# A change to a kernel

A Trainium2 kernel in Tile. Each change is traced through the code before it is run; then its result is given, and at the end why.

## The inputs

From the reference program:

~~~python
D_MODEL = 2048
BATCH = 1
SEQ = 256
DEPTH = 1
MLA_HEADS = 8
Q_LORA = 512
KV_LORA = 512
QK_NOPE = 128
QK_ROPE = 64
V_DIM = 128
ROPE_THETA = 10000.0
Q_BLOCK = 128
DIL_HEADS = 8
DIL_DIM = 128
DIL_PATTERNS = ((128, 1), (512, 4), (2048, 16))
DIL_BLOCK = 64
N_BRANCH = 2
D_FF = -(-8 * D_MODEL // (3 * 256)) * 256
RMS_EPS = 1e-6
NEG_INF = -1e30
D_IN = Q_LORA + KV_LORA + QK_ROPE + 3 * DIL_HEADS * DIL_DIM + N_BRANCH * D_MODEL
kernel_name = "hybrid_mla_dilated_gated_encoder"
_drawn_inputs = setup_inputs
def setup_inputs(seed: int = 0) -> dict:
    key = jax.random.key(seed)
    ks = jax.random.split(key, 22)
    def dense(k, fan_in, fan_out):
        return jax.random.normal(k, (DEPTH, fan_in, fan_out), jnp.float32) * fan_in ** -0.5
    def gain(k, n):
        return 1.0 + 0.05 * jax.random.normal(k, (DEPTH, n), jnp.float32)
    return {
        "x": jax.random.normal(ks[0], (BATCH, SEQ, D_MODEL), jnp.float32),
        "g_mix": gain(ks[1], D_MODEL),
        "w_in": dense(ks[2], D_MODEL, D_IN),
        "b_gate": 0.02 * jax.random.normal(ks[3], (DEPTH, N_BRANCH * D_MODEL), jnp.float32),
        "g_cq": gain(ks[4], Q_LORA),
        "w_uq": dense(ks[5], Q_LORA, MLA_HEADS * (QK_NOPE + QK_ROPE)),
        "g_ckv": gain(ks[6], KV_LORA),
        "w_ukv": dense(ks[7], KV_LORA, MLA_HEADS * (QK_NOPE + V_DIM)),
        "g_q_nope": gain(ks[8], QK_NOPE),
        "g_q_rope": gain(ks[9], QK_ROPE),
        "g_k_nope": gain(ks[10], QK_NOPE),
        "g_k_rope": gain(ks[11], QK_ROPE),
        "g_q_dil": gain(ks[12], DIL_DIM),
        "g_k_dil": gain(ks[13], DIL_DIM),
        "w_o_mla": dense(ks[14], MLA_HEADS * V_DIM, D_MODEL),
        "w_o_dil": dense(ks[15], DIL_HEADS * DIL_DIM, D_MODEL),
        "w_o": dense(ks[16], D_MODEL, D_MODEL),
        "g_ffn": gain(ks[17], D_MODEL),
        "w_gate_up": dense(ks[18], D_MODEL, 2 * D_FF),
        "w_down": dense(ks[19], D_FF, D_MODEL),
    }
def setup_inputs(seed=0):
    import zlib
    import numpy as np
    out = dict(_drawn_inputs(seed))
    spreads = {}
    factors = {'g_mix': 3.71,
     'b_gate': 8.0,
     'g_cq': 8.0,
     'g_ckv': 8.0,
     'g_q_nope': 8.0,
     'g_q_rope': 8.0,
     'g_k_nope': 8.0,
     'g_k_rope': 8.0,
     'g_q_dil': 8.0,
     'g_k_dil': 8.0,
     'g_ffn': 7.393}
    for name, (base, spread) in spreads.items():
        noise = np.random.default_rng([zlib.crc32(name.encode()), seed]).standard_normal(out[name].shape)
        drawn = base * np.exp(spread * noise) if base else spread * noise
        out[name] = __import__('jax').numpy.asarray(drawn.astype(out[name].dtype))
    for name, factor in factors.items():
        out[name] = (out[name] * factor).astype(out[name].dtype)
    return out
~~~

## The kernel

This version passes the check below.

~~~python
import math
from collections import deque
from contextlib import ExitStack
import numpy as np
import concourse.bass as bass
import concourse.tile as tile
from concourse import mybir
from concourse._compat import with_exitstack
from concourse.masks import make_identity
F32 = mybir.dt.float32
F32R = mybir.dt.float32r
AF = mybir.ActivationFunctionType
ALU = mybir.AluOpType
AX = mybir.AxisListType
PSUM = bass.MemoryType.PSUM
P = 128
S = 256
NT = S // P
DM = 2048
KD = DM // P
QL = 512
KVL = 512
H = 8
NOPE = 128
ROPE = 64
DFF = 5632
EPS = 1e-6
NEG = -1e30
PATTERNS = ((128, 1), (512, 4), (2048, 16))
MLA_SCALE = (NOPE + ROPE) ** -0.5
DIL_SCALE = 128 ** -0.5
OFF_B = QL + KVL
OFF_GATE = OFF_B + ROPE + 3 * H * 128
CK = 4
AHEAD = 2
PARTS = ((0, 3), (3, 5), (5, 7), (7, 9), (9, 11))
NPAIR = KD // 2
FAST = (3, 5, 7)
class Job:
    def __init__(self, gen, after=()):
        self.gen, self.after, self.ready, self.done = gen, tuple(after), 0, False
    def runnable(self, step):
        return not self.done and self.ready <= step and all(a.done for a in self.after)
    def advance(self, step):
        try:
            gap = next(self.gen)
            self.ready = step + gap
        except StopIteration:
            self.done = True
    def finish(self, step):
        for a in self.after:
            a.finish(step)
        while not self.done:
            self.advance(step)
class Group:
    def __init__(self, w, c0, n, ks, lhs, evac, needs=None, sizes=None):
        self.w, self.c0, self.n, self.ks = w, c0, n, ks
        self.lhs, self.evac, self.needs = lhs, evac, needs or {}
        self.sizes = sizes
class Quad:
    def __init__(self, group, i):
        self.group, self.i, self.fast = group, i, i in FAST
        plain = [k for k in range(NPAIR) if k not in FAST]
        self.first, self.last_plain = i == plain[0], i == plain[-1]
        self.first_fast, self.last = i == FAST[0], i == FAST[-1]
class Flag:
    def __init__(self):
        self.done = False
    def finish(self, step):
        assert self.done
    def advance(self, step):
        pass
@with_exitstack
def layer_kernel(ctx: ExitStack, tc: tile.TileContext, a: dict, out: bass.AP):
    nc = tc.nc
    cp = ctx.enter_context(tc.tile_pool(name="cp", bufs=1))
    tp = ctx.enter_context(tc.tile_pool(name="tp", bufs=28))
    xp = ctx.enter_context(tc.tile_pool(name="xp", bufs=3))
    wp = ctx.enter_context(tc.tile_pool(name="wp", bufs=6))
    sp = ctx.enter_context(tc.tile_pool(name="sp", bufs=4))
    psm = ctx.enter_context(tc.tile_pool(name="psm", bufs=2, space=PSUM))
    pss = ctx.enter_context(tc.tile_pool(name="pss", bufs=2, space=PSUM))
    ctx.enter_context(tc.manual_schedule())
    def t4(shape, name, dt=F32):
        return tp.tile(shape, dt, name=name, tag="t4")
    def small(shape, name):
        return cp.tile(shape, F32, name=name)
    def w8(name):
        return wp.tile([P, 4, 512], F32R, name=name, tag="w8")
    held = {}
    spare = deque()
    def half_side(name):
        if not held:
            return side(name)[:, :512]
        spare.rotate(-1)
        return held["q"][spare[-1]]
    def hold_banks():
        for n in "AB":
            held[n] = psm.tile([P, NT, 512], F32, name=f"m{n}", tag="main")
        for n in "CD":
            held[n] = side(f"s{n}").rearrange("p (t n) -> p t n", t=NT)
        held["q"] = {m: held[n][:, i] for n, ms in (("A", (1, 6)), ("B", (7, 5)), ("C", (3, 2)), ("D", (4, 0)))
                     for i, m in enumerate(ms)}
        spare.extend((1, 6, 7, 5))
    def side(name):
        return pss.tile([P, 1024], F32, name=name, tag="side")
    def f32(ap):
        return ap.bitcast(F32)
    xd = a["x"][0].rearrange("(t p) d -> p t d", p=P)
    od = out[0].rearrange("(t p) d -> p t d", p=P)
    W = {n: a[n][0] for n in ("w_in", "w_uq", "w_ukv", "w_o_mla", "w_o_dil", "w_o", "w_gate_up", "w_down")}
    ident = small([P, P], "ident")
    make_identity(nc, ident)
    mhalf = small([P, 32], "mhalf")
    nc.gpsimd.memset(mhalf, -0.5)
    rows = [("g_cq", 4), ("g_ckv", 4), ("g_q_nope", 1), ("g_k_nope", 1), ("g_q_dil", 1), ("g_k_dil", 1), ("g_ffn", KD)]
    nrow = sum(n for _, n in rows)
    gmix_rows, grow = small([KD, P], "gmix_rows"), small([nrow, P], "grow")
    gmix, gcol = small([P, KD], "gmix"), small([P, nrow + 2], "gcol")
    gat, r0 = {}, 0
    for name, n in rows:
        gat[name] = r0
        r0 += n
    def load_rows():
        for name, n in rows:
            nc.gpsimd.dma_start(grow[gat[name]:gat[name] + n, :], a[name][0].rearrange("(k p) -> k p", p=P))
    xn = [t4([P, NT, 512], f"xn{c}") for c in range(4)]
    def load_x(lo, hi):
        nc.sync.dma_start(xn[lo // 512][:, :, lo % 512:(hi - 1) % 512 + 1], xd[:, :, lo:hi])
    nc.sync.dma_start(gmix_rows, a["g_mix"][0].rearrange("(k p) -> k p", p=P))
    load_x(0, 128)
    pg = side("pg")
    nc.tensor.transpose(pg[:, :KD], gmix_rows, ident[:KD, :KD])
    nc.scalar.copy(gmix, pg[:, :KD])
    gqk_mla, gqk_dil = gcol[:, nrow:nrow + 1], gcol[:, nrow + 1:nrow + 2]
    def job_gains():
        pg = side("pg2")
        nc.tensor.transpose(pg[:, :nrow], grow, ident[:nrow, :nrow])
        nc.scalar.copy(gcol[:, :nrow], pg[:, :nrow])
        nc.vector.tensor_mul(gqk_mla, gain("g_q_nope", 0), gain("g_k_nope", 0))
        nc.vector.tensor_mul(gqk_dil, gain("g_q_dil", 0), gain("g_k_dil", 0))
        return
        yield
    gains = Job(job_gains())
    def gain(name, k):
        if name == "g_mix":
            return gmix[:, k:k + 1]
        i = gat[name] + k
        return gcol[:, i:i + 1]
    def rstd_of(ss, d, name):
        n = math.prod(ss.shape[1:])
        v = small(list(ss.shape), name + "_v")
        r = small(list(ss.shape), name)
        nc.gpsimd.tensor_scalar(v, ss, 1.0 / d, EPS, op0=ALU.mult, op1=ALU.add)
        flat = (lambda z: z) if len(ss.shape) == 2 else (lambda z: z.rearrange("p a b -> p (a b)"))
        nc.gpsimd.tensor_tensor(flat(r), flat(v), mhalf[:, :n], op=ALU.pow)
        return r
    def split_evac(*parts):
        for hi, lo, ps, scale in parts:
            if scale is None:
                nc.scalar.copy(hi, ps)
            else:
                nc.scalar.activation(hi, ps, AF.Copy, scale=scale)
        for hi, lo, ps, scale in parts:
            if scale is None:
                nc.vector.tensor_sub(lo, ps, f32(hi))
            else:
                nc.vector.scalar_tensor_tensor(lo, ps, scale, f32(hi), op0=ALU.mult, op1=ALU.subtract)
    def split_pair(h, l, x):
        nc.scalar.copy(h, x)
        nc.vector.tensor_sub(l, x, f32(h))
    class Act:
        def __init__(self, name, nk):
            self.name, self.nk = name, nk
            self.h, self.l = {}, {}
        def tiles(self, q):
            if q not in self.h:
                self.h[q] = t4([P, 4, S], f"{self.name}h{q}", F32R)
                self.l[q] = t4([P, 4, S], f"{self.name}l{q}", F32R)
            return self.h[q], self.l[q]
        def __call__(self, k):
            return self.h[k // 4][:, k % 4, :], self.l[k // 4][:, k % 4, :]
    def transpose_in(act, k0, nk, src, gname=None):
        ps = side(f"tr_{act.name}{k0}").rearrange("p (k s) -> p k s", s=S)
        for k in range(nk):
            for t in range(NT):
                nc.tensor.transpose(ps[:, k, t * P:(t + 1) * P], src(t, k0 + k), ident)
        h, l = act.tiles(k0 // 4)
        o = k0 % 4
        if gname is None:
            split_evac((h[:, o:o + nk], l[:, o:o + nk], ps[:, :nk], None))
        else:
            split_evac(*((h[:, o + k], l[:, o + k], ps[:, k], gain(gname, k0 + k)) for k in range(nk)))
    xT = Act("xT", KD)
    def job_x(k0, nk):
        transpose_in(xT, k0, nk, lambda t, k: xn[k // 4][:, t, (k % 4) * P:(k % 4 + 1) * P], "g_mix")
        return
        yield
    xjobs, xjob_of = [], {}
    for k, nk in [(0, 1), (1, 1)] + [(k, 2) for k in range(2, KD, 2)]:
        xjobs.append(Job(job_x(k, nk)))
        for i in range(nk):
            xjob_of[k + i] = xjobs[-1]
    ssx = small([P, NT, 4], "ssx")
    st = {}
    def job_xstat():
        for c in range(4):
            sq = t4([P, NT, 512], f"sqx{c}")
            for t in range(NT):
                nc.scalar.activation(sq[:, t], xn[c][:, t], AF.Square, accum_out=ssx[:, t, c:c + 1])
            yield 2
        s2 = small([P, NT], "ssx2")
        nc.vector.tensor_reduce(s2, ssx, axis=AX.X, op=ALU.add)
        st["x"] = rstd_of(s2, DM, "rx")
    xstat = Job(job_xstat())
    jobs = deque()
    limited = deque()
    cT, latjob = {"cq": Act("cqT", 4), "ckv": Act("ckvT", 4)}, {}
    def job_lat(which, ps):
        c = t4([P, NT, 512], which)
        ss = small([P, NT], "ss" + which)
        sq = t4([P, NT, 512], "sq" + which)
        for t in range(NT):
            nc.vector.tensor_scalar_mul(c[:, t], ps[:, t], st["x"][:, t:t + 1])
            nc.scalar.activation(sq[:, t], c[:, t], AF.Square, accum_out=ss[:, t:t + 1])
        st[which] = rstd_of(ss, 512, "r" + which)
        yield 3
        transpose_in(cT[which], 0, 2, lambda t, k: c[:, t, k * P:(k + 1) * P], "g_" + which)
        yield 1
        transpose_in(cT[which], 2, 2, lambda t, k: c[:, t, k * P:(k + 1) * P], "g_" + which)
    def evac_lat(which):
        def evac(ps, step):
            latjob[which] = Job(job_lat(which, ps), [xstat, gains])
            latjob[which].ready = step + 2
            jobs.append(latjob[which])
        return evac
    pb = {}
    segs = (("kr", 0, ROPE), ("qd", ROPE, 1024), ("kd", ROPE + 1024, 1024), ("vd", ROPE + 2048, 1024))
    def seg_tile(n):
        if n not in pb:
            if n == "kr":
                st["kr_tile"] = small([P, NT, ROPE], "kr")
                pb[n] = [st["kr_tile"][:, t] for t in range(NT)]
            elif n == "vd":
                pb[n] = [[t4([P, 1024], f"{n}{t}{c}", F32R) for c in "hl"] for t in range(NT)]
            else:
                pb[n] = [t4([P, 1024], f"{n}{t}") for t in range(NT)]
        return pb[n]
    bdone = {}
    def evac_b(j):
        lo, hi = 448 * j, 448 * (j + 1)
        def evac(ps, step):
            for n, o, w in segs:
                b, e = max(lo, o), min(hi, o + w)
                if b < e:
                    dst = seg_tile(n)
                    rs = [(ps[:, t, b - lo:e - lo], st["x"][:, t:t + 1]) for t in range(NT)]
                    if n == "vd":
                        split_evac(*((dst[t][0][:, b - o:e - o], dst[t][1][:, b - o:e - o], *rs[t]) for t in range(NT)))
                    else:
                        for t, (src, r) in enumerate(rs):
                            nc.scalar.activation(dst[t][:, b - o:e - o], src, AF.Copy, scale=r)
                    if e == o + w:
                        bdone[n].done = True
        return evac
    for n in ("kr", "qd", "kd", "vd"):
        bdone[n] = Flag()
    mla = {}
    def evac_uq(p):
        def evac(ps, step):
            mla["qk", p] = t4([P, 2, NT, 2, NOPE], f"qk{p}")
            mla["r", p] = t4([P, 4, NT, 2, ROPE], f"aux{p}")
            v = ps[:, :, :384].rearrange("p t (h d) -> p t h d", h=2)
            for t in range(NT):
                r = st["cq"][:, t:t + 1]
                nc.scalar.activation(mla["qk", p][:, 0, t], v[:, t, :, :NOPE], AF.Copy, scale=r)
                nc.vector.tensor_scalar_mul(mla["r", p][:, 0, t], v[:, t, :, NOPE:], r)
        return evac
    def evac_ukv(p):
        def evac(ps, step):
            mla["v", p] = t4([P, 2, NT, 2, 128], f"v{p}", F32R)
            v = ps.rearrange("p t (h d) -> p t h d", h=2)
            rs = [st["ckv"][:, t:t + 1] for t in range(NT)]
            for t in range(NT):
                nc.scalar.activation(mla["qk", p][:, 1, t], v[:, t, :, :NOPE], AF.Copy, scale=rs[t])
            split_evac(*((mla["v", p][:, 0, t], mla["v", p][:, 1, t], v[:, t, :, NOPE:], rs[t]) for t in range(NT)))
            attn["mla", p].ready = step + 1
            limited.append(attn["mla", p])
        return evac
    cosd = small([P, NT, ROPE], "cosd")
    sind = small([P, NT, ROPE], "sind")
    gr = small([P, 2, ROPE], "gr")
    rt = small([P, 4, NT, ROPE], "rt")
    tab = {}
    def load_late():
        nc.sync.dma_start(cosd, a["cosd"].rearrange("(t p) d -> p t d", p=P))
        nc.sync.dma_start(sind, a["sind"].rearrange("(t p) d -> p t d", p=P))
        for i, n in enumerate(("g_q_rope", "g_k_rope")):
            src = a[n][0]
            nc.sync.dma_start(gr[:, i, :], bass.AP(tensor=src.tensor, offset=src.offset, ap=[[0, P], [1, ROPE]]))
            for m, tb in enumerate((cosd, sind)):
                nc.vector.tensor_mul(rt[:, 2 * i + m], tb, gr[:, i, None, :].to_broadcast([P, NT, ROPE]))
    def rope(x, A, B, nh, i):
        c = rt[:, 2 * i, :, None, :].to_broadcast([P, NT, nh, ROPE])
        s = rt[:, 2 * i + 1, :, None, :].to_broadcast([P, NT, nh, ROPE])
        nc.vector.tensor_mul(A, x, c)
        nc.vector.tensor_mul(B, x, s)
        h = ROPE // 2
        nc.vector.tensor_sub(x[..., :h], A[..., :h], B[..., h:])
        nc.vector.tensor_add(x[..., h:], B[..., :h], A[..., h:])
    krT = {}
    def job_prep_kr():
        kr = st["kr_tile"]
        ss = small([P, NT], "ss_kr")
        sq = small([P, NT, ROPE], "sq_kr")
        for t in range(NT):
            nc.scalar.activation(sq[:, t], kr[:, t], AF.Square, accum_out=ss[:, t:t + 1])
        r = rstd_of(ss, ROPE, "r_kr")
        yield 2
        aux = t4([P, 4, NT, 2, ROPE], "auxk")
        x = aux[:, 0, :, :1]
        for t in range(NT):
            nc.vector.tensor_scalar_mul(x[:, t, 0], kr[:, t], r[:, t:t + 1])
        rope(x, aux[:, 1, :, :1], aux[:, 2, :, :1], 1, 1)
        km = t4([P, NT, 2, 128], "krm")
        nc.gpsimd.memset(km, 0.0)
        nc.vector.tensor_copy(km[:, :, 0, :ROPE], x[:, :, 0])
        nc.vector.tensor_copy(km[:, :, 1, ROPE:], x[:, :, 0])
        yield 2
        ps = side("krps").rearrange("p (v s) -> p v s", s=S)
        for v in range(2):
            for t in range(NT):
                nc.tensor.transpose(ps[:, v, t * P:(t + 1) * P], km[:, t, v], ident)
        krT["h"] = cp.tile([P, 2, S], F32R, name="krTh")
        krT["l"] = cp.tile([P, 2, S], F32R, name="krTl")
        split_evac((krT["h"], krT["l"], ps[:, :2], None))
    prep = {"kr": Job(job_prep_kr(), [bdone["kr"]])}
    oT = {"mla": Act("oaT", H), "dil": Act("obT", H)}
    def mm3(ps, ah, al, bh, bl, first, last):
        nc.tensor.matmul(ps, ah, bh, start=first, stop=False)
        nc.tensor.matmul(ps, ah, bl, start=False, stop=False)
        nc.tensor.matmul(ps, al, bh, start=False, stop=last)
    def job_attn(kind, p):
        h0 = 2 * p
        nm = f"{kind}{p}"
        if kind == "mla":
            qk, aux = mla["qk", p], mla["r", p]
            ss, v, r = (small([P, 12], f"{nm}{c}") for c in ("ss", "vv", "rr"))
            sq = t4([P, 2, NT, 2, NOPE], nm + "sq")
            for c in range(2):
                nc.scalar.activation(sq[:, c], qk[:, c], AF.Square)
            nc.scalar.activation(aux[:, 1], aux[:, 0], AF.Square)
            nc.vector.tensor_reduce(ss[:, :8], sq.rearrange("p c t h d -> p (c t h) d"), axis=AX.X, op=ALU.add)
            nc.vector.tensor_reduce(ss[:, 8:], aux[:, 1].rearrange("p t h d -> p (t h) d"), axis=AX.X, op=ALU.add)
            for b, e, d in ((0, 8, NOPE), (8, 12, ROPE)):
                nc.gpsimd.tensor_scalar(v[:, b:e], ss[:, b:e], 1.0 / d, EPS, op0=ALU.mult, op1=ALU.add)
            nc.gpsimd.tensor_tensor(r, v, mhalf[:, :12], op=ALU.pow)
            yield 2
            z = qk.rearrange("p c t h d -> p (c t h) d")
            nc.vector.tensor_mul(z, z, r[:, :8, None].to_broadcast([P, 8, NOPE]))
            z = aux[:, 0].rearrange("p t h d -> p (t h) d")
            nc.vector.tensor_mul(z, z, r[:, 8:, None].to_broadcast([P, 4, ROPE]))
            rope(aux[:, 0], aux[:, 1], aux[:, 2], 2, 0)
            yield 2
            q, k = ([qk[:, c, t] for t in range(NT)] for c in range(2))
            g, sc = gqk_mla, MLA_SCALE
            vh, vl = ([mla["v", p][:, c, t] for t in range(NT)] for c in range(2))
        else:
            q, k = ([z.rearrange("p (h d) -> p h d", h=H)[:, h0:h0 + 2] for z in pb[n]] for n in ("qd", "kd"))
            vh, vl = ([pb["vd"][t][c].rearrange("p (h d) -> p h d", h=H)[:, h0:h0 + 2] for t in range(NT)]
                      for c in range(2))
            g = gqk_dil
        ps = side(nm + "qk").rearrange("p (c h s) -> p c h s", c=2, h=2)
        for c, z in enumerate((q, k)):
            for e in range(2):
                for t in range(NT):
                    nc.tensor.transpose(ps[:, c, e, t * P:(t + 1) * P], z[t][:, e], ident)
        qh, ql = t4([P, 2, 2, S], nm + "qkh", F32R), t4([P, 2, 2, S], nm + "qkl", F32R)
        split_evac((qh[:, 0], ql[:, 0], ps[:, 0], g), (qh[:, 1], ql[:, 1], ps[:, 1], None))
        yield 1
        if kind == "mla":
            pr = side(nm + "r")
            for t in range(NT):
                nc.tensor.transpose(pr[:, t * P:(t + 1) * P], aux[:, 0, t].rearrange("p h d -> p (h d)"), ident)
            rhl = sp.tile([P, 2, S], F32R, name=nm + "rhl", tag="rhl", bufs=2)
            split_evac((rhl[:, 0], rhl[:, 1], pr[:, :S], None))
        else:
            A = t4([P, 2, NT, S], nm + "A")
            for e in range(2):
                slope = 2.0 ** (-8.0 * (h0 + e + 1) / H)
                nc.vector.scalar_tensor_tensor(A[:, e], tab["t"][:, 0], -slope, tab["t"][:, 1],
                                               op0=ALU.mult, op1=ALU.add)
        yield 1
        ps = side(nm + "s").rearrange("p (h t s) -> p h t s", h=2, t=NT)
        for e in range(2):
            for t in range(NT):
                s = slice(t * P, (t + 1) * P)
                mm3(ps[:, e, t], qh[:, 0, e, s], ql[:, 0, e, s], qh[:, 1, e], ql[:, 1, e], True, kind != "mla")
                if kind == "mla":
                    mm3(ps[:, e, t], rhl[:, 0, s], rhl[:, 1, s], krT["h"][:, e], krT["l"][:, e], False, True)
        pr = t4([P, 4, S], nm + "p")
        sv = ps.rearrange("p h t s -> p (h t) s")
        mx = sp.tile([P, 4, 4], F32, name=nm + "mx", tag="mx")
        if kind == "mla":
            src, esc = sv, sc
        else:
            for e in range(2):
                for t in range(NT):
                    nc.vector.scalar_tensor_tensor(pr[:, 2 * e + t], sv[:, 2 * e + t], st["rqd"][:, t, h0 + e:h0 + e + 1],
                                                   A[:, e, t], op0=ALU.mult, op1=ALU.add)
            src, esc = pr, 1.0
        nc.vector.tensor_reduce(mx[:, 0], src, axis=AX.X, op=ALU.max)
        nc.vector.tensor_scalar_mul(mx[:, 1], mx[:, 0], -esc)
        yield 1
        for i in range(4):
            nc.scalar.activation(pr[:, i], src[:, i], AF.Exp, bias=mx[:, 1, i:i + 1], scale=esc,
                                 accum_out=mx[:, 2, i:i + 1])
        yield 1
        nc.vector.reciprocal(mx[:, 3], mx[:, 2])
        nc.vector.tensor_mul(pr, pr, mx[:, 3, :, None].to_broadcast([P, 4, S]))
        yield 2
        ps = side(nm + "pt").rearrange("p (h c s) -> p h c s", h=2, c=2)
        for e in range(2):
            for c in range(2):
                for t in range(NT):
                    nc.tensor.transpose(ps[:, e, c, t * P:(t + 1) * P], pr[:, 2 * e + t, c * P:(c + 1) * P], ident)
        th, tl = t4([P, 2, 2, S], nm + "th", F32R), t4([P, 2, 2, S], nm + "tl", F32R)
        split_evac((th, tl, ps, None))
        yield 2
        ps = side(nm + "o").rearrange("p (h s) -> p h s", s=S)
        for e in range(2):
            for c in range(2):
                mm3(ps[:, e], vh[c][:, e], vl[c][:, e], th[:, e, c], tl[:, e, c], c == 0, c == 1)
        oh, ol = oT[kind].tiles(p // 2)
        o = (p % 2) * 2
        split_evac((oh[:, o:o + 2], ol[:, o:o + 2], ps[:, :2], None))
    def job_prep_dil(n):
        z = [t.rearrange("p (h d) -> p h d", h=H) for t in pb[n]]
        ss = small([P, NT, H], "ss_" + n)
        for t in range(NT):
            sq = t4([P, H, 128], f"sq_{n}{t}")
            nc.scalar.activation(sq, z[t], AF.Square)
            nc.vector.tensor_reduce(ss[:, t], sq, axis=AX.X, op=ALU.add)
            yield 1
        r = rstd_of(ss, 128, "r_" + n)
        yield 2
        if n == "qd":
            st["rqd"] = small([P, NT, H], "rqd")
            nc.vector.tensor_scalar_mul(st["rqd"], r, DIL_SCALE)
        else:
            for t in range(NT):
                nc.vector.tensor_mul(z[t], z[t], r[:, t, :, None].to_broadcast([P, H, 128]))
                yield 1
    for n in ("qd", "kd"):
        prep[n] = Job(job_prep_dil(n), [bdone[n]])
    attn = {}
    for p in range(4):
        attn["mla", p] = Job(job_attn("mla", p), [prep["kr"], gains])
        attn["dil", p] = Job(job_attn("dil", p), [prep["qd"], prep["kd"], bdone["vd"]])
    g0, tj, mT, gbias = {}, {}, Act("mT", KD), {}
    mjobs = {}
    def load_bias(c):
        b = sp.tile([P, 512], F32, name=f"bias{c}", tag="bias", bufs=2)
        src = a["b_gate"][0]
        nc.sync.dma_start(b, bass.AP(tensor=src.tensor, offset=src.offset + c * 512, ap=[[0, P], [1, 512]]))
        gbias[c] = b
    def gate_evac(ps, c, name):
        z = t4([P, NT, 512], name)
        for t in range(NT):
            nc.vector.scalar_tensor_tensor(z[:, t], ps[:, t], st["x"][:, t:t + 1], gbias[c], op0=ALU.mult, op1=ALU.add)
        return z
    def evac_g0(j):
        def evac(ps, step):
            g0[j] = gate_evac(ps, j, f"g0_{j}")
        return evac
    def evac_ya(j):
        def evac(ps, step):
            nc.scalar.activation(g0[j], g0[j], AF.Sigmoid)
            nc.vector.tensor_mul(g0[j], ps, g0[j])
        return evac
    def evac_g1(j):
        def evac(ps, step):
            tj[j] = gate_evac(ps, 4 + j, f"g1_{j}")
            nc.scalar.activation(tj[j], tj[j], AF.Sigmoid)
        return evac
    def evac_yb(j):
        def evac(ps, step):
            nc.vector.tensor_mul(tj[j], ps, tj[j])
            nc.vector.tensor_add(tj[j], tj[j], g0[j])
            def job():
                transpose_in(mT, 4 * j, 4, lambda t, k: tj[j][:, t, (k % 4) * P:(k % 4 + 1) * P])
                return
                yield
            mjobs[j] = Job(job())
            mjobs[j].ready = step + 2
            jobs.append(mjobs[j])
        return evac
    x1, hP, hjobs, xres = {}, {}, {}, {}
    ss2 = small([P, NT, 4], "ss2")
    def load_xres(j):
        xres[j] = t4([P, NT, 512], f"xres{j}")
        nc.sync.dma_start(xres[j], xd[:, :, j * 512:(j + 1) * 512])
    hq = {}
    def job_h(i):
        ps = half_side(f"tr_h{i}").rearrange("p (k s) -> p k s", s=S)
        for k in range(2):
            f = 2 * i + k
            for t in range(NT):
                nc.tensor.transpose(ps[:, k, t * P:(t + 1) * P], x1[f // 4][:, t, (f % 4) * P:(f % 4 + 1) * P], ident)
        g = [gain("g_ffn", 2 * i + k) for k in range(2)]
        if i not in FAST:
            hP[i] = t4([P, 2, 2, S], f"hP{i}", F32R)
            split_evac(*((hP[i][:, 0, k], hP[i][:, 1, k], ps[:, k], g[k]) for k in range(2)))
        else:
            v, l, h = t4([P, 8, P], f"hs{i}"), t4([P, 7, P], f"hsl{i}", F32R), t4([P, 7, P], f"hsh{i}", F32R)
            nc.scalar.activation(v[:, 0:8:7], ps[:, 0].rearrange("p (t s) -> p t s", t=NT), AF.Copy, scale=g[0])
            nc.scalar.activation(v[:, 1:3], ps[:, 1].rearrange("p (t s) -> p t s", t=NT), AF.Copy, scale=g[1])
            nc.vector.tensor_sub(v[:, 3], v[:, 7], v[:, 2])
            nc.vector.tensor_sub(v[:, 4], v[:, 7], v[:, 0])
            nc.vector.tensor_sub(v[:, 5], v[:, 0], v[:, 3])
            nc.vector.tensor_sub(v[:, 6], v[:, 1], v[:, 5])
            split_pair(h, l, v[:, :7])
            hq[i] = (h, l)
        return
        yield
    def evac_wo(j):
        def evac(ps, step):
            x1[j] = t4([P, NT, 512], f"x1_{j}")
            nc.vector.tensor_add(x1[j], ps, xres[j])
            sq = t4([P, NT, 512], f"sq1_{j}")
            for t in range(NT):
                nc.scalar.activation(sq[:, t], x1[j][:, t], AF.Square, accum_out=ss2[:, t, j:j + 1])
            for i in (2 * j, 2 * j + 1):
                hjobs[i] = Job(job_h(i))
                hjobs[i].ready = step + 2
                jobs.append(hjobs[i])
            if j == 3:
                s = small([P, NT], "ss2s")
                nc.vector.tensor_reduce(s, ss2, axis=AX.X, op=ALU.add)
                st["2"] = rstd_of(s, DM, "r2")
        return evac
    sg, hidT, djobs = {}, {}, {}
    def evac_pair(half, i, last):
        def evac(part, step):
            q = held["q"]
            z, u = t4([P, NT, 512], f"z{half}_{i}"), t4([P, NT, 512], f"u{half}_{i}")
            add, sub = nc.vector.tensor_add, nc.vector.tensor_sub
            nc.scalar.copy(u[:, 0], q[1])
            sub(z[:, 0], q[6], u[:, 0])
            add(u[:, 1], q[7], z[:, 0])
            add(z[:, 0], q[5], z[:, 0])
            add(z[:, 1], q[5], u[:, 1])
            add(z[:, 0], q[3], z[:, 0])
            add(z[:, 1], z[:, 1], part)
            add(u[:, 0], q[2], u[:, 0])
            sub(u[:, 1], q[4], u[:, 1])
            r = st["2"]
            for t in range(NT):
                nc.scalar.activation(z[:, t], z[:, t], AF.Silu, scale=r[:, t:t + 1])
            for t in range(NT):
                nc.vector.scalar_tensor_tensor(z[:, t], u[:, t], r[:, t:t + 1], z[:, t], op0=ALU.mult, op1=ALU.mult)
            def job():
                ps = held["D" if last else "A"].rearrange("p t (k s) -> p (t k) s", s=S)
                for k in range(4):
                    for t in range(NT):
                        nc.tensor.transpose(ps[:, k, t * P:(t + 1) * P], z[:, t, k * P:(k + 1) * P], ident)
                h, l = hidT[half].tiles(i)
                split_evac((h, l, ps, None))
                return
                yield
            djobs[half, i] = Job(job())
            djobs[half, i].ready = step + 2
            jobs.append(djobs[half, i])
        return evac
    def evac_down(half, j):
        def evac(ps, step):
            nc.vector.tensor_add(x1[j], ps, x1[j])
            if half == len(PARTS) - 1:
                nc.sync.dma_start(od[:, :, j * 512:(j + 1) * 512], x1[j])
        return evac
    def evac_last(ps, t):
        for c in range(t + 1):
            w = 512 // (t + 1)
            s = slice(w * c, w * (c + 1))
            nc.vector.tensor_add(x1[3][:, t, s], ps[:, s], x1[3][:, t, s])
            (nc.scalar if c else nc.sync).dma_start(od[:, t, 1536 + w * c:1536 + w * (c + 1)], x1[3][:, t, s])
    groups = []
    need_x = {k: (lambda k=k: [xjob_of[k]]) for k in range(KD)}
    def g_in(c0, n, evac, needs=None, sizes=None):
        groups.append(Group(W["w_in"], c0, n, range(KD), xT, evac, needs or need_x, sizes))
    def g_b(j):
        g_in(OFF_B + 448 * j, 448, evac_b(j))
    g_in(0, 512, evac_lat("cq"), sizes=[1, 1, 2, 4, 4, 4])
    g_in(512, 512, evac_lat("ckv"))
    g_b(0)
    for j in range(4):
        groups.append(Group(W["w_uq"], 384 * j, 384, range(4), cT["cq"], evac_uq(j), {0: lambda: [latjob["cq"]]}))
        groups.append(Group(W["w_ukv"], 512 * j, 512, range(4), cT["ckv"], evac_ukv(j), {0: lambda: [latjob["ckv"]]}))
        g_b(j + 1)
    g_b(5)
    g_b(6)
    for j in range(4):
        g_in(OFF_GATE + 512 * j, 512, evac_g0(j))
    def out_mla(j):
        groups.append(Group(W["w_o_mla"], 512 * j, 512, range(H), oT["mla"], evac_ya(j),
                            {k: (lambda k=k: [attn["mla", k // 2]]) for k in range(H)}))
    def out_dil(j):
        groups.append(Group(W["w_o_dil"], 512 * j, 512, range(H), oT["dil"], evac_yb(j),
                            {k: (lambda k=k: [attn["dil", k // 2]]) for k in range(H)}))
    for j in range(4):
        out_mla(j)
        g_in(OFF_GATE + 2048 + 512 * j, 512, evac_g1(j))
        if j:
            out_dil(j - 1)
    out_dil(3)
    for j in range(4):
        groups.append(Group(W["w_o"], 512 * j, 512, range(KD), mT, evac_wo(j),
                            {k: (lambda k=k: [mjobs[k // 4]]) for k in range(KD)}))
    ffn_at = len(groups)
    for half, (j0, j1) in enumerate(PARTS):
        js = range(j0, j1)
        hidT[half] = Act(f"hid{half}", 4 * len(js))
        for i, j in enumerate(js):
            needs = {k: (lambda k=k: [hjobs[k]]) for k in range(NPAIR)}
            needs[FAST[0]] = lambda: list(hjobs.values())
            if i:
                needs[FAST[0]] = lambda half=half, i=i: [djobs[half, i - 1]]
            groups.append(Group(W["w_gate_up"], 512 * j, 1024, range(NPAIR), None, evac_pair(half, i, i == len(js) - 1), needs))
        for j in range(4):
            wd = W["w_down"][js[0] * 512:(js[-1] + 1) * 512]
            groups.append(Group(wd, 512 * j, 512, range(4 * len(js)), hidT[half], evac_down(half, j),
                                {k: (lambda k=k, half=half: [djobs[half, k // 4]]) for k in range(4 * len(js))}))
    chunks, steps = [], []
    def add_chunk(gi, ks, q=None):
        g = groups[gi]
        c = len(chunks)
        chunks.append((g, gi, ks, q))
        if q:
            steps.append((c, ks, ks[0] == g.ks[0], ks[-1] == g.ks[-1]))
            return
        for o in range(0, len(ks), 2):
            sub = ks[o:o + 2]
            steps.append((c, sub, sub[0] == g.ks[0], sub[-1] == g.ks[-1]))
    def chunk_ks(g):
        ks, sizes, r = list(g.ks), list(g.sizes or []), []
        while ks:
            n = sizes.pop(0) if sizes else CK
            r.append(ks[:n])
            ks = ks[n:]
        return r
    gi = 0
    while gi < len(groups):
        g = groups[gi]
        if g.n == 1024:
            for i in g.ks:
                add_chunk(gi, [i], Quad(g, i))
        elif gi >= ffn_at:
            for two in (gi, gi + 2):
                for a_, b_ in zip(chunk_ks(groups[two]), chunk_ks(groups[two + 1])):
                    if two + 2 == len(groups):
                        continue
                    add_chunk(two, a_)
                    add_chunk(two + 1, b_)
            if two + 2 == len(groups):
                for e in (two, two + 1):
                    for ks in chunk_ks(groups[e]):
                        add_chunk(e, ks)
            gi += 3
        else:
            for ks in chunk_ks(g):
                add_chunk(gi, ks)
        gi += 1
    xt, parts, raws, gps = {}, {}, {}, {}
    first_step = {}
    for i, (c, _, _, _) in enumerate(steps):
        first_step.setdefault(chunks[c][1], i)
    early = {}
    def load(c):
        g, gi, ks, q = chunks[c]
        t = xt[c] = xp.tile([P, 4, 512], F32, name=f"x{c}", tag="x")
        if q:
            for kk in range(2):
                src = g.w[(2 * q.i + kk) * P:(2 * q.i + kk + 1) * P].rearrange("p (n f) -> p n f", n=2)
                nc.sync.dma_start(t[:, 2 * kk:2 * kk + 2], src[:, :, g.c0:g.c0 + 512])
            return
        if gi == 0 and c:
            load_x(ks[0] * P, (ks[-1] + 1) * P)
            if ks[-1] == KD - 1:
                load_rows()
        for o in range(0, len(ks), 2):
            sub = ks[o:o + 2]
            src = g.w[sub[0] * P:(sub[-1] + 1) * P, g.c0:g.c0 + g.n]
            nc.sync.dma_start(t[:, o:o + len(sub), :g.n], src.rearrange("(k p) n -> p k n", p=P))
    def split_fast(c):
        x = xt[c]
        rh, rl, r = (t4([P, 2, 512], f"{n}{c}", F32R) for n in ("rh", "rl", "r"))
        split_pair(rh, rl, x[:, 2:4])
        split_pair(r[:, 0], r[:, 1], x[:, 1])
        add = nc.vector.tensor_add
        add(x[:, 1], x[:, 0], x[:, 1])
        add(x[:, 0], x[:, 0], x[:, 2])
        add(x[:, 2], x[:, 1], x[:, 2])
        add(x[:, 3], x[:, 2], x[:, 3])
        raws[c] = {1: (r[:, 0], r[:, 1]), 3: (rh[:, 0], rl[:, 0]), 2: (rh[:, 1], rl[:, 1])}
    def split(c):
        g, gi, ks, q = chunks[c]
        if q and q.fast and c not in raws:
            split_fast(c)
        t = xt.pop(c)
        h, l = w8(f"wh{c}"), w8(f"wl{c}")
        s = (slice(None), slice(0, 4 if q else len(ks)), slice(0, 512 if q else g.n))
        split_pair(h[s], l[s], t[s])
        if q and q.fast:
            parts[c] = raws.pop(c) | {m: (h[:, n], l[:, n]) for n, m in enumerate((7, 5, 6, 4))}
        else:
            parts[c] = (h, l)
    def needs_of(i):
        c, ks, _, _ = steps[i]
        g = chunks[c][0]
        return [j for k in ks if k in g.needs for j in g.needs[k]()]
    FACTOR = {1: 0, 2: 1, 4: 2, 5: 3, 7: 4, 6: 5, 3: 6}
    PLAIN = {(0, 0): 3, (0, 1): 2, (1, 0): 0, (1, 1): 4}
    def products_quad(c):
        q = chunks[c][3]
        bank, w = held["q"], parts.pop(c)
        if not q.fast:
            h, l = w
            for t, n in ((1, 0), (0, 0), (0, 1), (1, 1)):
                m = PLAIN[t, n]
                for kk in range(2):
                    s = slice(t * P, (t + 1) * P)
                    mm3(bank[m], hP[q.i][:, 0, kk, s], hP[q.i][:, 1, kk, s], h[:, 2 * kk + n], l[:, 2 * kk + n],
                        q.first and kk == 0, q.last_plain and m == 0 and kk == 1)
        else:
            h, l = hq[q.i]
            for m in (1, 6, 7, 5, 3, 2, 4):
                f = FACTOR[m]
                mm3(bank[m], h[:, f], l[:, f], *w[m], q.first_fast and m in (1, 5, 6, 7), q.last)
        if q.last_plain:
            q.group.part = t4([P, 2, 512], f"part{c}")[:, 0]
            nc.scalar.copy(q.group.part, bank[0])
        return getattr(q.group, "part", None)
    DOWN = "ABCA"
    def products(i):
        c, ks, first, last = steps[i]
        g, gi, allks, q = chunks[c]
        if q:
            return products_quad(c)
        final = gi == len(groups) - 1
        if first and gi < ffn_at:
            ps = psm.tile([P, NT, 512], F32, name=f"g{gi}", tag="main")
            gps[gi] = [ps, ps[:, 0], ps[:, 1]]
        elif first:
            ps = held[DOWN[g.c0 // 512]]
            gps[gi] = [ps, ps[:, 0], ps[:, 1]]
        ps = gps[gi]
        h, l = parts[c]
        if ks[-1] == allks[-1]:
            del parts[c]
        def products_of(t, k):
            ah, al = g.lhs(k)
            n, s = k - allks[0], slice(t * P, (t + 1) * P)
            mm3(ps[1 + t][:, :g.n], ah[:, s], al[:, s], h[:, n, :g.n], l[:, n, :g.n], k == g.ks[0], k == g.ks[-1])
        if final and last:
            for t in range(NT):
                for k in ks:
                    products_of(t, k)
                evac_last(ps[1 + t], t)
        else:
            for k in ks:
                for t in range(NT):
                    products_of(t, k)
        return ps[0]
    names = [g.evac.__qualname__ for g in groups]
    def gidx(fn_name, nth=0):
        return [i for i, n in enumerate(names) if f".{fn_name}." in n][nth]
    def at(gi, fn, ahead=8):
        early.setdefault(max(0, first_step[gi] - ahead), []).append(fn)
    at(gidx("evac_b"), load_late)
    def load_tab():
        tab["t"] = t4([P, 2, NT, S], "tab").rearrange("p c t s -> p c (t s)")
        nc.sync.dma_start(tab["t"].rearrange("p c (t s) -> p c t s", t=NT),
                          a["tab"].rearrange("c (t p) s -> p c t s", p=P))
    at(gidx("evac_b", 5), load_tab)
    for j in range(4):
        at(gidx("evac_g0", j), lambda j=j: load_bias(j))
        at(gidx("evac_g1", j), lambda j=j: load_bias(4 + j))
        at(gidx("evac_wo", j), lambda j=j: load_xres(j))
    after_evac = {}
    after_evac[gidx("evac_b", 0)] = lambda: jobs.append(prep["kr"])
    after_evac[gidx("evac_b", 6)] = lambda: limited.extend(attn["dil", p] for p in range(4))
    n = len(chunks)
    ahead = {"load": 0, "split": 0}
    def loads(to):
        while ahead["load"] < min(to, n):
            load(ahead["load"])
            ahead["load"] += 1
    def splits(to):
        while ahead["split"] < min(to, n):
            c = ahead["split"]
            loads(c + 1)
            if c + 1 < n and chunks[c + 1][3] and chunks[c + 1][3].fast and c + 1 not in raws:
                loads(c + 2)
                split_fast(c + 1)
            split(c)
            ahead["split"] += 1
    loads(AHEAD + 1)
    xjobs[0].finish(0)
    splits(1)
    xjobs[1].finish(0)
    splits(2)
    jobs.extend((gains, xstat))
    gains.ready = 8
    xstat.ready = 2
    for i, (c, ks, first, last) in enumerate(steps):
        g, gi, allks, q = chunks[c]
        for fn in early.get(i, ()):
            fn()
        if ks[0] == allks[0]:
            loads(c + AHEAD + 2)
        if i + 1 < len(steps) and gi == 0:
            for j in needs_of(i + 1):
                j.finish(i)
        for j in needs_of(i):
            j.finish(i)
        if ks[0] == allks[0]:
            splits(c + AHEAD + 1)
            loads(c + AHEAD + 3)
        if gi == ffn_at and not held:
            hold_banks()
        ps = products(i)
        if last and gi < len(groups) - 1:
            g.evac(ps, i)
            if gi in after_evac:
                after_evac[gi]()
            for nme in ("qd", "kd"):
                if bdone[nme].done and prep[nme] not in jobs and not prep[nme].done and nme not in st:
                    st[nme] = True
                    jobs.append(prep[nme])
        ran = 0
        while jobs and jobs[0].done:
            jobs.popleft()
        for j in list(jobs):
            if ran < 1 and j.runnable(i):
                j.advance(i)
                ran += 1
        while limited and limited[0].done:
            limited.popleft()
        for j in list(limited)[:2]:
            if ran < 1 and j.runnable(i):
                j.advance(i)
                ran += 1
    assert not any(not j.done for j in jobs) and not limited
_INS = ["x", "g_mix", "w_in", "b_gate", "g_cq", "w_uq", "g_ckv", "w_ukv", "g_q_nope", "g_q_rope", "g_k_nope",
        "g_k_rope", "g_q_dil", "g_k_dil", "w_o_mla", "w_o_dil", "w_o", "g_ffn", "w_gate_up", "w_down"]
def _tables():
    f = np.float32
    inv = np.power(f(10000.0), -np.arange(0, ROPE, 2, dtype=f) / f(ROPE)).astype(f)
    ang = np.arange(S, dtype=f)[:, None] * inv[None, :]
    cos, sin = np.cos(ang).astype(f), np.sin(ang).astype(f)
    d = np.abs(np.arange(S)[:, None] - np.arange(S)[None, :])
    count = np.zeros((S, S), np.int64)
    for window, dil in PATTERNS:
        count += (d % dil == 0) & (d // dil <= window // (2 * dil))
    logc = np.where(count > 0, np.log(np.maximum(count, 1).astype(np.float64)), NEG).astype(f)
    return {
        "cosd": np.concatenate([cos, cos], 1),
        "sind": np.concatenate([sin, sin], 1),
        "tab": np.stack([d.astype(f), logc]),
    }
def kernel(**inputs):
    import concourse.bacc as _bacc
    from concourse.bass_utils import run_bass_kernel_spmd as _run
    nc = _bacc.Bacc("TRN2", target_bir_lowering=False, num_devices=1)
    arrays, args = {}, {}
    given = {n: np.ascontiguousarray(inputs[n]) for n in _INS} | _tables()
    for name, arr in given.items():
        arrays[f"in_{name}_dram"] = arr
        args[name] = nc.dram_tensor(f"in_{name}_dram", arr.shape, mybir.dt.from_np(arr.dtype), kind="ExternalInput").ap()
    out = nc.dram_tensor("out_0_dram", (1, S, DM), F32, kind="ExternalOutput").ap()
    with tile.TileContext(nc) as tc:
        layer_kernel(tc, args, out)
    r = _run(nc, [arrays], core_ids=[0])
    return r.results[0]["out_0_dram"]
~~~

## The check

Each version is built for the chip and then run in the instruction-level simulator with its race detector on. The run must end, and the outputs must be finite and agree with the reference within bounds. A version can fail by a data race, a semaphore race, a deadlock, NaN or inf, wrong values, a read of memory that it has not written, or a refusal by the build. The simulator fills memory that was never written with NaN and refuses most reads of bytes that still belong to an earlier tile. Tile gives a tile its slot at its first write; tiles of one tag take their slots in the order in which the code first writes them, while other ready work may be reordered; a deadlock over slots is found when the kernel is built.

## Change 1, to the kernel above

~~~diff
--- before.py
+++ after.py
@@ -74,8 +74,8 @@
 def layer_kernel(ctx: ExitStack, tc: tile.TileContext, a: dict, out: bass.AP):
     nc = tc.nc
     cp = ctx.enter_context(tc.tile_pool(name="cp", bufs=1))
-    tp = ctx.enter_context(tc.tile_pool(name="tp", bufs=28))
-    xp = ctx.enter_context(tc.tile_pool(name="xp", bufs=3))
+    tp = ctx.enter_context(tc.tile_pool(name="tp", bufs=26))
+    xp = ctx.enter_context(tc.tile_pool(name="xp", bufs=4))
     wp = ctx.enter_context(tc.tile_pool(name="wp", bufs=6))
     sp = ctx.enter_context(tc.tile_pool(name="sp", bufs=4))
     psm = ctx.enter_context(tc.tile_pool(name="psm", bufs=2, space=PSUM))
~~~

### Trace

1. The diff has two hunk lines.
 - `tp` goes from `bufs=28` to `bufs=26`: tag "t4", at most 4 KiB per slot.
 - `xp` goes from `bufs=3` to `bufs=4`: tag "x", `[P, 4, 512]` F32, 8 KiB per slot.

 No index, shape, PSUM pool or semaphore line changes.

2. Space: `tp` loses 2 × 4096 = 8192 bytes per partition and `xp` gains 4·512·4 = 8192. The total is unchanged, so no refusal for space. Closed.

3. `xp` with four slots: `xt[c]` is written in `load(c)` in chunk order, and the load-ahead is set by `AHEAD`, not by the pool size. A larger pool only adds freedom. Closed.

4. Does tag "t4" still fit 26 slots in the FFN? Long-lived tiles are `x1` 4, `hP` 5 and `hq` 3 × 2 = 6, giving 15. In the third pair of part 0, `hidT` holds 4, and two fast chunks hold `rh, rl, r` each, 6. That gives 25. At `part`, only one fast chunk remains: 23. The FFN fits.

5. Steps for the earlier phases: group 0 takes 0–8, ckv 9–16, b0 17–24, then three groups per j of 2+2+8 steps up to 72, b5 73–80, b6 81–88, g0_0 89–96, g0_1 97–104. At step 72 the count is `xT` 8, `qd` 2, `kd` 2, `vd` 4, `oT["mla"]` 4, `tab` 1 = 21. MLA pair 3 adds v, qh, ql, and `sq_kd0` adds one: 25. This fits too.

6. Dilated attention starts at step 88 through `limited.extend(attn["dil", p] ...)`. One job advances per step (`ran < 1`) among `list(limited)[:2]`. The trips are:
 - 88 to 92: dil0 transposes, `A`, scores, exp, normalise (`yield 2`).
 - 93: dil1 writes its qh, ql. 94: dil0 writes th, tl. 95: dil1 writes `A`.
 - 96: `evac_g0(0)` writes `g0_0`, then dil0 finishes and writes two `oT["dil"]` tiles.
 - 97 to 99: dil1 scores, exp, normalise; next ready at 101.
 - 100: dil2 writes qh, ql. 101: dil1 writes th, tl.

7. Step 96: at the write of `g0_0`, 21 + th, tl of dil0 + qh, ql, A of dil1 + 1 = 27. Is this already stuck at 26? The matmuls of dil0's "o" read th and tl, need only a free "side" slot, and do not depend on `g0_0`. They are on TensorE and the write of `g0_0` is on VectorE, so they can run first and free two slots. This point alone is not a proof.

8. Step 101: long-lived tiles are now 21 + `oT["dil"]` 2 + `g0_0` 1 = 24. Adding dil2's qh, ql makes 26. dil1's `pr` is freed by the "pt" transposes before `split_evac((th, tl, ps, None))`. So the first write of `th` finds all 26 slots taken.

9. Can reordered work free one?
 - dil2's qh, ql are last read by its score matmuls into `side(nm + "s")`. In tag "side" the order is dil2 "qk", dil1 "pt", dil1 "o", dil2 "s". The first write of "o" is `mm3(ps[:, e], vh..., th[:, e, c], ...)`, which reads `th`. So "s" cannot be written before `th`.
 - `qd`, `kd`, `vd`, `tab` wait for dil3, whose side tiles come later still and whose `A` is a later t4 write.
 - `oT["mla"]` is read by `out_mla`, whose main banks follow g0_1 to g0_3. With two "main" slots, those need `evac_g0` to write t4 tiles that follow `th`.
 - `xT` is needed up to the last g1 group, `g0_0` up to `evac_ya`, and `oT["dil"]` up to `out_dil`, all behind the same chain.

 Nothing releases a slot: `th` waits on a release that itself waits on `th`.

10. Does the count agree with the passing constant? The same point needs 24 + qh, ql + th, tl = 28, exactly the old `bufs=28`. One step later dil2's `A` would be the 29th, but dil1's "o" matmuls then free th and tl without needing `A`. The old constant is just enough.

11. No other access is altered: no operand, engine or PSUM bank changes, so no race or wrong value arises ahead of this. The fault is a cycle over "t4" slots at dil1's `th`, present in every schedule that keeps the tag order, and it is found at the build. The forecast is a deadlock.

Verdict before the run: it deadlocks (chance of passing: 4 in 100).

### Result

The version deadlocked.

~~~text
DeadlockException: Deadlock detected!
Tile dil1th_2617 (needed by I-2619, InstTensorCopy from kernel.py::161) is waiting for a slot of tag 't4' of pool 'tp' (bufs=26); all of that tag's slots are held by dil2qkh_2583, dil2qkl_2584, g0_0_2462, kd0_1282, kd1_1283, oaTh0_1132, oaTh1_1808, oaTl0_1133, oaTl1_1809, obTh0_2478, obTl0_2479, qd0_699, qd1_700, tab_1717, vd0h_1915, vd0l_1916, vd1h_1917, vd1l_1918, xTh0_115, xTh1_186, xTh2_247, xTh3_301, xTl0_116, xTl1_187, xTl2_248, xTl3_302.
Tile bias3_2706 (needed by I-2707, InstDMACopy from kernel.py::465) is waiting for a slot of tag 'bias' of pool 'sp' (bufs=2); all of that tag's slots are held by bias1_2274, bias2_2482.
If the tiles on a line above must be live at the same time, raise bufs= for their tag or give some of them another tag.
  line 881, in kernel: with tile.TileContext(nc) as tc:
~~~

## Trying a fix

Steps 8 to 10 found this: `dil1th_2617` is refused while `xTh0_115`, `dil2qkh_2583`, `g0_0_2462` and the others named fill all 26 slots. `bias3_2706` waits as a consequence, behind `bias1_2274` and `bias2_2482`. A repair must supply 28 slots and, to keep the total unchanged, find 8192 bytes elsewhere.

~~~diff
--- before.py
+++ after.py
@@ -75,5 +75,5 @@
     nc = tc.nc
     cp = ctx.enter_context(tc.tile_pool(name="cp", bufs=1))
-    tp = ctx.enter_context(tc.tile_pool(name="tp", bufs=26))
+    tp = ctx.enter_context(tc.tile_pool(name="tp", bufs=28))
     xp = ctx.enter_context(tc.tile_pool(name="xp", bufs=4))
     wp = ctx.enter_context(tc.tile_pool(name="wp", bufs=6))
@@ -332,6 +332,6 @@
             for t in range(NT):
                 nc.tensor.transpose(ps[:, v, t * P:(t + 1) * P], km[:, t, v], ident)
-        krT["h"] = cp.tile([P, 2, S], F32R, name="krTh")
-        krT["l"] = cp.tile([P, 2, S], F32R, name="krTl")
+        kt = t4([P, 2, 2, S], "krT", F32R)
+        krT["h"], krT["l"] = kt[:, 0], kt[:, 1]
         split_evac((krT["h"], krT["l"], ps[:, :2], None))
     prep = {"kr": Job(job_prep_kr(), [bdone["kr"]])}
@@ -383,5 +383,5 @@
             for t in range(NT):
                 nc.tensor.transpose(pr[:, t * P:(t + 1) * P], aux[:, 0, t].rearrange("p h d -> p (h d)"), ident)
-            rhl = sp.tile([P, 2, S], F32R, name=nm + "rhl", tag="rhl", bufs=2)
+            rhl = sp.tile([P, 2, S], F32R, name=nm + "rhl", tag="rhl", bufs=1)
             split_evac((rhl[:, 0], rhl[:, 1], pr[:, :S], None))
         else:
@@ -461,5 +461,5 @@
     mjobs = {}
     def load_bias(c):
-        b = sp.tile([P, 512], F32, name=f"bias{c}", tag="bias", bufs=2)
+        b = sp.tile([P, 512], F32, name=f"bias{c}", tag="bias", bufs=1)
         src = a["b_gate"][0]
         nc.sync.dma_start(b, bass.AP(tensor=src.tensor, offset=src.offset + c * 512, ap=[[0, P], [1, 512]]))
@@ -784,6 +784,6 @@
     at(gidx("evac_b", 5), load_tab)
     for j in range(4):
-        at(gidx("evac_g0", j), lambda j=j: load_bias(j))
-        at(gidx("evac_g1", j), lambda j=j: load_bias(4 + j))
+        at(gidx("evac_g0", j), lambda j=j: load_bias(j), 0)
+        at(gidx("evac_g1", j), lambda j=j: load_bias(4 + j), 0)
         at(gidx("evac_wo", j), lambda j=j: load_xres(j))
     after_evac = {}
~~~

The 28 slots meet the count at `th`, with `xp` kept at four. Moving `krT` out of `cp` saves 4096 bytes, and single `rhl` and `bias` slots save 2048 each, which balances the total. `krT` adds one t4 tile only until the last MLA scores, in a stretch that built with 26. Each `rhl` and each later-loaded `bias` is written after its predecessor's last read in code order. The remaining risk is an uncounted overlap. Chance of passing: 88 in 100.

The patched version passed the check.

The pass confirms that 28 t4 slots with four `xp` slots build, fit and compute correctly; it was not run on a chip. The patch cures the shortage and gives up the smaller `tp`, the eight-step bias load-ahead, and double-buffered `rhl` and `bias`. No run tested those hunks alone. "A repair must supply 28 slots" is too strong: fewer live tiles would also serve. "Built with 26" is too strong as well: that build did not finish, but `dil2qkh_2583` held a slot, so every t4 tile of the MLA stretch before it had been given one.

## Why change 1 failed

The rule that decides comes from the stated Tile behaviour: tiles of one tag get slots in code order, and a first write waits until a slot is released. When each release needs work that comes behind that write, no reordering helps. Before the change, `bufs=28` protected `split_evac((th, tl, ps, None))`: both tiles got slots, so dil1's "o" matmuls could read and free them.

On a chip. The build stops while the instructions are being ordered, so no program exists and nothing reaches a chip.

The trace in hindsight. Steps 8 and 9 decided it, and the holder list matches their count tile for tile. One detail of step 9 is false: `g0_0` is needed up to `evac_yb(0)`, where `nc.vector.tensor_add(tj[j], tj[j], g0[j])` reads it, and not only up to `evac_ya`; that end lies later still, so the cycle stands. The failing build settles the doubt in step 7: 27 tiles were wanted at `g0_0`, yet `g0_0` and both `obT` tiles hold slots, so dil0's tiles were released in time. The FFN count in step 4 was not tested at 26 slots; the patched version ran that phase with 28. The `bias` wait was not foreseen, but it does not change the cause.

To carry over. When a pool's `bufs` is lowered, count the live tiles of each tag at its first writes, above all where interleaved jobs overlap with long-lived tiles. Where the count exceeds the slots, check whether any holder can be released without that write.
